# A change to a kernel

A Trainium2 kernel in Tile for eight cores. Each change is traced through the code before it is run; then its result is given, and at the end why.

## The inputs

From the reference program:

~~~python
D_MODEL = 1024
BATCH = 1
SEQ = 256
DEPTH = 2
CHUNK = 64
MIX_WIDTH = D_MODEL
N_MIXERS = 4
GROUP_WIDTH = MIX_WIDTH // N_MIXERS
POOL_WINDOWS = (2, 4, 8, 16)
POOL_GROUP = GROUP_WIDTH // len(POOL_WINDOWS)
SGU_HEADS = 4
SGU_BLOCK = 128
SGU_HEAD_DIM = GROUP_WIDTH // SGU_HEADS
LRU_BLOCKS = 4
LRU_BLOCK_DIM = GROUP_WIDTH // LRU_BLOCKS
CONV_WIDTH = 4
LRU_C = 8.0
HGRN_HEADS = 4
HGRN_HEAD_DIM = GROUP_WIDTH // HGRN_HEADS
N_IN_SLICES = 9
IN_WIDTH = N_IN_SLICES * GROUP_WIDTH
D_FF = 7 * D_MODEL // 2
N_EXPERTS = 8
TOP_K = 2
N_DENSE = (DEPTH + 1) // 2
N_MOE = DEPTH // 2
EPS = 1e-6
MIN_FORGET = 1e-30
kernel_name = 'hybrid_stream_block'
~~~

The reference program's inputs, by name, type and shape, before any split over the cores:

~~~text
x: bfloat16 [1, 256, 1024]
c: bfloat16 [1, 1024]
w_mod: bfloat16 [2, 1024, 6144]
b_mod: bfloat16 [2, 6144]
norm_mix: bfloat16 [2, 1024]
norm_ffn: bfloat16 [2, 1024]
norm_final: bfloat16 [1024]
w_in: bfloat16 [2, 1024, 2304]
w_out: bfloat16 [2, 1024, 1024]
pool_w: bfloat16 [2, 4, 64, 64]
pool_scale: bfloat16 [2, 256]
pool_out_norm: bfloat16 [2, 256]
sgu_ws: bfloat16 [2, 4, 128, 128]
sgu_b: bfloat16 [2, 4, 128]
sgu_out_norm: bfloat16 [2, 256]
conv_w: bfloat16 [2, 4, 256]
conv_b: bfloat16 [2, 256]
lru_wa: bfloat16 [2, 4, 64, 64]
lru_ba: bfloat16 [2, 256]
lru_wx: bfloat16 [2, 4, 64, 64]
lru_bx: bfloat16 [2, 256]
lru_lambda: bfloat16 [2, 256]
lru_out_norm: bfloat16 [2, 256]
hgrn_gamma: bfloat16 [2, 256]
hgrn_out_norm: bfloat16 [2, 256]
ffn_w1: bfloat16 [1, 1024, 3584]
ffn_w3: bfloat16 [1, 1024, 3584]
ffn_w2: bfloat16 [1, 3584, 1024]
router_w: bfloat16 [1, 1024, 8]
router_b: bfloat16 [1, 8]
moe_w1: bfloat16 [1, 8, 1024, 3584]
moe_w3: bfloat16 [1, 8, 1024, 3584]
moe_w2: bfloat16 [1, 8, 3584, 1024]
~~~

## The kernel

This version passes the check below. Lines that stand in the diff are not repeated here, as marked.

~~~python
import numpy as np
import ml_dtypes
import concourse.bass as bass
import concourse.tile as tile
from concourse import mybir
BF = mybir.dt.bfloat16
F32 = mybir.dt.float32
AF = mybir.ActivationFunctionType
OP = mybir.AluOpType
G8 = [list(range(8))]
H4 = ("core_a", "core_b")
A8 = ("core_a", "core_b", "hbm")
EPS = 1e-6
def input_shard_spec():
    return {
        "w_mod": (None, None, A8),
        "b_mod": (None, A8),
        "w_out": (None, None, A8),
        "pool_w": (None, H4, None, None),
        "pool_scale": (None, H4),
        "sgu_ws": (None, H4, None, None),
        "sgu_b": (None, H4, None),
        "conv_w": (None, None, H4),
        "conv_b": (None, H4),
        "lru_wa": (None, H4, None, None),
        "lru_ba": (None, H4),
        "lru_wx": (None, H4, None, None),
        "lru_bx": (None, H4),
        "lru_lambda": (None, H4),
        "hgrn_gamma": (None, H4),
        "ffn_w1": (None, None, A8),
        "ffn_w3": (None, None, A8),
        "ffn_w2": (None, A8, None),
        "moe_w1": (None, A8, None, None),
        "moe_w3": (None, A8, None, None),
        "moe_w2": (None, A8, None, None),
    }
def _tables():
    bf = ml_dtypes.bfloat16
    ident = np.eye(128, dtype=np.float32)
    pool = np.zeros((4, 128, 2, 256), np.float32)
    for g, win in enumerate((2, 4, 8, 16)):
        for t in range(256):
            n = min(t + 1, win)
            for s in range(t - n + 1, t + 1):
                pool[g, s % 128, s // 128, t] += 1.0 / n
            pool[g, t % 128, t // 128, t] -= 1.0
    s = np.arange(32)[:, None]
    t = np.arange(32)[None, :]
    m6 = np.zeros((128, 6, 32), np.float32)
    lv = [(s == t)]
    for L in (1, 2, 4, 8, 16):
        lv.append((s // (2 * L) == t // (2 * L)) & (s % (2 * L) < L) & (t % (2 * L) >= L))
    for i, m in enumerate(lv):
        m6[:, i, :] = np.tile(m.astype(np.float32), (4, 1))
    s = np.arange(128)[:, None]
    t = np.arange(128)[None, :]
    m2 = np.zeros((128, 2, 128), np.float32)
    for i, L in enumerate((32, 64)):
        m2[:, i, :] = (s // (2 * L) == t // (2 * L)) & (s % (2 * L) < L) & (t % (2 * L) >= L)
    qm = np.zeros((128, 4, 32), np.float32)
    for p in range(128):
        qm[p, p // 32, :] = 1.0
    tri = (s <= t).astype(np.float32)
    blk = (s // 64 == t // 64).astype(np.float32) / 256.0
    sel = np.zeros((128, 128), np.float32)
# ... lines 67 to 74 stand in the diff
    nc = tc.nc
    V, S, PE, GP, SP = nc.vector, nc.scalar, nc.tensor, nc.gpsimd, nc.sync
    out = outs[0]
    cnp, pnp = _tables()
# ... lines 79 to 85 stand in the diff
            return pool.tile(shape, dt, name=name, tag=name, **kw)
        S.preload_act_table_set("exp_and_others")
        sp_pid = SP.partition_id()
        sp_h = SP.snap(sp_pid // 2)
        v_pid = V.partition_id()
        v_h = V.snap(v_pid // 2)
        v_j = V.snap(v_pid % 2)
        xt = t_("xt", [128, 2, 1024], BF, cst)
        SP.dma_start(out=xt[:], in_=ins["x"][0].rearrange("(b p) d -> p b d", p=128))
        cw = cnp.shape[1]
        con = t_("con", [128, cw], BF, cst)
        S.dma_start(out=con[:], in_=ctab[:, :])
        o = 0
        ident = con[:, 0:128]; o = 128
        m6 = con[:, o:o + 192].rearrange("p (l t) -> p l t", l=6); o += 192
        m2 = con[:, o:o + 256].rearrange("p (l t) -> p l t", l=2); o += 256
        qm = con[:, o:o + 128].rearrange("p (q t) -> p q t", q=4); o += 128
# ... lines 103 to 136 stand in the diff
        def small(name, shape, src, eng, dt=BF):
            tl = t_(name, shape, dt, cst)
            eng.dma_start(out=tl[:], in_=src, allow_slow_non_contiguous=True) if False else eng.dma_start(out=tl[:], in_=src)
            return tl
        bmod = small("bmod", [128, 2, 6], ins["b_mod"][:, :].rearrange("l (m p) -> p l m", p=128), S)
        nmix = small("nmix", [128, 2, 8], ins["norm_mix"][:, :].rearrange("l (k p) -> p l k", p=128), S)
        nffn = small("nffn", [128, 2, 8], ins["norm_ffn"][:, :].rearrange("l (k p) -> p l k", p=128), S)
        nfin = small("nfin", [128, 8], ins["norm_final"][:].rearrange("(k p) -> p k", p=128), S)
        pw = small("pw", [64, 2, 64], ins["pool_w"][:, 0].rearrange("l i j -> i l j"), GP)
        psc = small("psc", [64, 2], ins["pool_scale"][:, :].rearrange("l c -> c l"), GP)
        ws = small("ws", [128, 2, 128], ins["sgu_ws"][:, 0].rearrange("l t s -> t l s"), GP)
        sgb = small("sgb", [1, 2, 128], ins["sgu_b"][:, 0:1].rearrange("l o t -> o l t"), GP)
        gain = t_("gain", [128, 2, 8], BF, cst)
        for m, nme in enumerate(("pool_out_norm", "sgu_out_norm", "lru_out_norm", "hgrn_out_norm")):
            for l in range(2):
                GP.dma_start(out=gain[(m % 2) * 64:(m % 2) * 64 + 64, l, m // 2::2],
                             in_=ins[nme][l].rearrange("(h q) -> q h", q=64))
        cvw = t_("cvw", [64, 2, 4], BF, cst)
        for l in range(2):
            GP.dma_start(out=cvw[:, l, :], in_=ins["conv_w"][l].rearrange("k c -> c k"))
        cvb = t_("cvb", [128, 2], BF, cst)
        for hf in range(2):
            GP.dma_start(out=cvb[hf * 64:hf * 64 + 64, :], in_=ins["conv_b"][:, :].rearrange("l c -> c l"))
        wax = t_("wax", [64, 2, 128], BF, cst)
        GP.dma_start(out=wax[:, :, 0:64], in_=ins["lru_wa"][:, 0].rearrange("l i j -> i l j"))
        GP.dma_start(out=wax[:, :, 64:128], in_=ins["lru_wx"][:, 0].rearrange("l i j -> i l j"))
        bax = t_("bax", [128, 2], BF, cst)
        GP.dma_start(out=bax[0:64, :], in_=ins["lru_ba"][:, :].rearrange("l c -> c l"))
        GP.dma_start(out=bax[64:128, :], in_=ins["lru_bx"][:, :].rearrange("l c -> c l"))
        lam = small("lam", [64, 2], ins["lru_lambda"][:, :].rearrange("l c -> c l"), GP)
        gam = small("gam", [64, 2], ins["hgrn_gamma"][:, :].rearrange("l c -> c l"), GP)
        rw = small("rw", [128, 8, 8], ins["router_w"][0].rearrange("(k p) e -> p k e", p=128), GP)
# ... lines 169 to 183 stand in the diff
        V.memset(onesk[:], 1.0 / 1024)
        ones64 = t_("ones64", [128, 64], BF, cst)
        V.memset(ones64[:], 1.0 / 64)
        xpad = t_("xpad", [64, 259], BF, cst)
        V.memset(xpad[:, 0:3], 0.0)
        RS1 = t_("RS1", [128, 256], BF, cst)
        V.memset(RS1[64:128, :], 1.0)
        onef = t_("onef", [128, 256], F32, cst)
        V.memset(onef[:], 1.0)
        def rsq(dst, src, tmp):
            S.activation(tmp, src, AF.Ln, bias=EPS)
            S.activation(dst, tmp, AF.Exp, scale=-0.5)
        def sil2(dst, th, x):
            V.scalar_tensor_tensor(dst, th, 1.0, x, OP.add, OP.mult)
        lamf = t_("lamf", [64, 2], F32, cst)
        V.tensor_copy(lamf[:], lam[:])
        la = t_("la", [64, 2], F32, cst)
        V.scalar_tensor_tensor(la[:], lamf[:], -1.0, lamf[:], OP.mult, OP.min)
        S.activation(la[:], la[:], AF.Exp)
        S.activation(la[:], la[:], AF.Ln, bias=1.0)
        V.tensor_scalar(lamf[:], lamf[:], 0.0, None, OP.min)
        c2 = t_("c2", [64, 2], F32, cst)
        V.tensor_sub(c2[:], lamf[:], la[:])
        V.tensor_scalar(c2[:], c2[:], 4.0, None, OP.mult)
        c16 = t_("c16", [64, 2], F32, cst)
        V.tensor_scalar(c16[:], c2[:], 2.0, None, OP.mult)
        baxh = t_("baxh", [128, 2], F32, cst)
        V.tensor_scalar(baxh[:], bax[:], 0.5, None, OP.mult)
        cvbf = t_("cvbf", [128, 2], F32, cst)
        V.tensor_copy(cvbf[:], cvb[:])
        pscf = t_("pscf", [64, 2], F32, cst)
        V.tensor_copy(pscf[:], psc[:])
        lbt = t_("lbt", [64, 1], F32, cst)
        V.tensor_sub(lbt[:], gam[:, 1:2], gam[:, 0:1])
        S.activation(lbt[:], lbt[:], AF.Tanh, scale=0.5)
        hc = t_("hc", [128, 4], F32, cst)
        V.tensor_scalar(hc[64:128, 0:1], lbt[:], -0.25, 0.25, OP.mult, OP.add)
        V.tensor_scalar(hc[64:128, 1:2], lbt[:], 0.25, 0.75, OP.mult, OP.add)
        V.tensor_scalar(hc[64:128, 2:3], lbt[:], 0.125, -0.125, OP.mult, OP.add)
        V.tensor_scalar(hc[64:128, 3:4], lbt[:], -0.125, 0.125, OP.mult, OP.add)
        cvwf = t_("cvwf", [64, 2, 4], F32, cst)
        V.tensor_copy(cvwf[:], cvw[:])
        cdg = t_("cdg", [64, 2, 4, 128], BF, cst)
        for l in range(2):
            for k in range(4):
                V.tensor_scalar(cdg[:, l, k, :], dup[0:64, :], cvwf[:, l, k:k + 1], None, OP.mult)
        wsT = t_("wsT", [128, 2, 128], BF, cst)
        for l in range(2):
            p_ = pp.tile([128, 1024], BF, name="psb", tag="ps")
            PE.transpose(p_[:, 0:128], ws[:, l, :], ident)
            V.tensor_mul(wsT[:, l, :], p_[:, 0:128], tri)
        xall = t_("xall", [128, 8, 256], BF, wk)
        for q in range(2):
            p_ = pp.tile([128, 1024], BF, name="psb", tag="ps")
            for kk in range(4):
                for b in range(2):
                    k = q * 4 + kk
                    PE.transpose(p_[:, kk * 256 + b * 128: kk * 256 + (b + 1) * 128], xt[:, b, k * 128:(k + 1) * 128], ident)
            V.tensor_copy(xall[:, q * 4:(q + 1) * 4, :], p_[:].rearrange("p (k t) -> p k t", k=4))
        xown = t_("xown", [128, 256], F32, cst)
        V.tensor_copy(xown[:], xall[:, bass.ds(v_pid, 1), :].rearrange("p o t -> p (o t)"))
        cps = pp.tile([128, 1024], BF, name="psb", tag="ps")
        PE.transpose(cps[:, 0:8], c8[:], ident[0:8, 0:8])
        cth = t_("cth", [128, 8], F32, cst)
        S.activation(cth[:], cps[:, 0:8], AF.Tanh, scale=0.5)
        cact = t_("cact", [128, 8], BF, cst)
        sil2(cact[:], cth[:], cps[:, 0:8])
        def collective(dst, src, repeat=None, rearrange=None, reduce=None):
            kw = dict(repeat=repeat) if repeat else (dict(rearrange=rearrange) if rearrange else dict(reduce=reduce, op=OP.add))
            with tc.collective(replica_groups=G8, shared_outs=[dst], shared_ins=[src] if reduce else [], sems=1) as cc:
                (r,) = cc.sems
                n = cc.remote_dma_broadcast_einops(dst, src, remote_sem=r, **kw)
                cc.wait_inc(r, n, acquire=[dst], acquire_for_writing=[src] if reduce else [])
        def do_mod(l, w):
            mp = ps()
            for m in range(6):
                for k in range(8):
                    PE.matmul(mp[:, m:m + 1], w[:, k, m * 128:(m + 1) * 128], cact[:, k:k + 1], start=(k == 0), stop=(k == 7))
            mo = t_(f"mo{l}", [128, 6], F32, cst)
            V.scalar_tensor_tensor(mo[:], mp[:, 0:6], 0.5, bmod[:, l, :], OP.mult, OP.add)
            mc = t_(f"mc{l}", [128, 8, 6], F32, cst)
            collective(mc[:], mo[:], repeat="R p m -> S p R m")
            mcf = mc[:].rearrange("p r m -> p (r m)")
            gc = t_(f"gc{l}", [128, 2, 8], F32, cst)
            V.scalar_tensor_tensor(gc[:, 0, :], mcf[:, 8:16], 1.0, nmix[:, l, :], OP.add, OP.mult)
# ... lines 269 to 283 stand in the diff
            for k in range(8):
                PE.matmul(p_[:, 0:256], onesk[:], sq[:, k, :], start=(k == 0), stop=(k == 7))
            r = t_("rstd", [128, 256], BF)
            rl = t_("rl", [128, 256])
            rsq(r[:], p_[:, 0:256], rl[:])
            return r
        def norm_h(src, gcol, shcol):
            r = rms_bcast(src, "n")
            h = t_("h", [128, 8, 256], BF)
            xr = t_("xr", [128, 8, 256], BF)
            for k in range(8):
                V.tensor_mul(xr[:, k, :], src[:, k, :], r[:])
                if k % 2 == 0:
                    S.activation(h[:, k, :], xr[:, k, :], AF.Identity, bias=shcol[:, k:k + 1], scale=gcol[:, k:k + 1])
                else:
                    V.tensor_scalar(h[:, k, :], xr[:, k, :], gcol[:, k:k + 1], shcol[:, k:k + 1], OP.mult, OP.add)
            return h
        def share_x():
            xs = t_("xs", [128, 256], BF)
            V.tensor_copy(xs[:], xown[:])
# ... lines 304 to 314 stand in the diff
                p_ = ps()
                for k in range(8):
                    PE.matmul(p_[:, 0:256], wf[:, k, i * 128:(i + 1) * 128], h[:, k, :], start=(k == 0), stop=(k == 7))
                return p_
            psC = feat(2)
            psB = feat(1)
            psT = []
            for b in range(2):
                p_ = ps()
                for k in range(8):
                    PE.matmul(p_[:, 0:384], h[:, k, b * 128:(b + 1) * 128], wtk[:, k, :], start=(k == 0), stop=(k == 7))
                psT.append(p_)
            psA = feat(0)
            y2 = t_("y2", [128, 2, 256], BF)
            tok = t_("tok", [128, 2, 128], BF)
            for b in range(2):
                S.copy(tok[:, b, :], psT[b][:, 256:384])
            S.preload_act_table_set("gelu_apprx_tanh_and_others")
            thC = t_("thC", [128, 256])
            S.activation(thC[:], psC[:, 0:256], AF.Tanh, scale=0.5)
            S.copy(xpad[:, 3:259], psB[0:64, 0:256])
            thg = t_("thg", [128, 256])
            S.activation(thg[64:128, :], psB[64:128, 0:256], AF.Tanh, scale=0.5)
            uu = t_("uu", [128, 256])
            S.activation(uu[:], psA[:, 0:256], AF.Gelu_apprx_tanh)
            vf = t_("vf", [128, 2, 256])
            for b in range(2):
                S.activation(vf[:, b, :], psT[b][:, 0:256], AF.Gelu_apprx_tanh)
            psX = ps()
            for k in range(4):
                PE.matmul(psX[:, 0:256], cdg[:, l, k, :], xpad[:, k:k + 256], start=(k == 0), stop=(k == 3))
            xc2 = t_("xc2", [128, 256])
            S.activation(xc2[64:128, :], psX[64:128, 0:256], AF.Identity, bias=cvbf[64:128, l:l + 1])
            xcb = t_("xcb", [64, 256], BF)
            V.tensor_scalar(xcb[:], psX[0:64, 0:256], cvbf[0:64, l:l + 1], None, OP.add)
            psG = ps()
            PE.matmul(psG[:, 0:256], wax[:, l, :], xcb[:], start=True, stop=True)
            thG = t_("thG", [128, 256])
            S.activation(thG[:], psG[:, 0:256], AF.Tanh, scale=0.5, bias=baxh[:, l:l + 1])
            S.preload_act_table_set("natural_log_exp_and_others")
            q2 = t_("q2", [64, 256])
            sil2(q2[:], thC[0:64, :], psC[0:64, 0:256])
            Fc = t_("Fc", [64, 256])
            kk = t_("kk", [64, 256])
            if l == 0:
                V.tensor_scalar(kk[:], thC[64:128, :], -0.25, 0.25, OP.mult, OP.add)
                V.tensor_scalar(Fc[:], thC[64:128, :], 0.5, 0.5, OP.mult, OP.add)
            else:
                V.tensor_scalar(Fc[:], thC[64:128, :], hc[64:128, 0:1], hc[64:128, 1:2], OP.mult, OP.add)
                V.tensor_scalar(kk[:], thC[64:128, :], hc[64:128, 2:3], hc[64:128, 3:4], OP.mult, OP.add)
            V.tensor_scalar(Fc[:], Fc[:], 1e-30, None, OP.max)
            Bc = t_("Bc", [64, 256])
# ... lines 367 to 374 stand in the diff
                for b in range(2):
                    for qd in range(4):
                        c0 = b * 128 + qd * 32
                        PE.matmul(pS[qd * 32:qd * 32 + 32, idx, b, :], lh[:, c0:c0 + 32], rh[:, c0:c0 + 32], start=True, stop=True)
            diag(0, kb, qb)
            ps2 = ps()
            p2 = ps2[:].rearrange("p (l b t) -> p l b t", l=2, b=2)
            ps3 = ps()
            L = 1
            idx = 1
            while L <= 128:
                QK = wk.tile([64, 256], BF, name="QK", tag="QK", bufs=3)
                def vw(tl):
                    return tl[:].rearrange("p (n s l) -> p n s l", s=2, l=L)
                nb = 128 // L
                V.tensor_mul(vw(QK)[:, :, 0, :], vw(kk)[:, :, 0, :], vw(Bc)[:, :, 0, :])
                V.tensor_mul(vw(QK)[:, :, 1, :], vw(q2)[:, :, 1, :], vw(Fc)[:, :, 1, :])
                if L < 128:
                    V.tensor_mul(vw(Bc)[:, :, 0, :], vw(Bc)[:, :, 0, :], vw(Fc)[:, :, 1, L - 1:L].to_broadcast([64, nb, L]))
                    V.tensor_mul(vw(Fc)[:, :, 1, :], vw(Fc)[:, :, 1, :], vw(Fc)[:, :, 0, L - 1:L].to_broadcast([64, nb, L]))
                if L <= 16:
                    diag(idx, QK, QK)
                elif L <= 64:
                    for b in range(2):
                        PE.matmul(p2[:, 0 if L == 32 else 1, b, :], QK[:, b * 128:(b + 1) * 128], QK[:, b * 128:(b + 1) * 128], start=True, stop=True)
                else:
                    PE.matmul(ps3[:, 0:128], QK[:, 0:128], QK[:, 128:256], start=True, stop=True)
                idx += 1
                L *= 2
            sm = t_("sm", [128, 6, 2, 32])
            V.tensor_mul(sm[:], pS, m6.unsqueeze(2).to_broadcast([128, 6, 2, 32]))
            sr = t_("sr", [128, 2, 32])
            V.tensor_reduce(sr[:], sm[:].rearrange("p l b t -> p b t l"), mybir.AxisListType.X, OP.add)
            Sd = t_("Sd", [128, 2, 4, 32], BF)
            for b in range(2):
# ... lines 410 to 415 stand in the diff
            for b in range(2):
                oo = psO[64:128, b * 128:(b + 1) * 128]
                vt = tok[:, b, 64:128]
                PE.matmul(oo, vt, s2[:, 0, b, :], start=True, stop=False)
                PE.matmul(oo, vt, s2[:, 1, b, :], start=False, stop=False)
                if b == 1:
                    PE.matmul(oo, tok[:, 0, 64:128], s3[:], start=False, stop=False)
                PE.matmul(oo, vt, Sd[:, b].rearrange("p q t -> p (q t)"), start=False, stop=True)
            sqo = t_("sqo", [128, 256], BF)
            S.activation(sqo[64:128, :], psO[64:128, 0:256], AF.Square)
            psN = ps()
            PE.matmul(psN[64:128, 0:256], ones64[64:128, :], sqo[64:128, :], start=True, stop=True)
            rso = t_("rso", [128, 256])
            rsq(rso[64:128, :], psN[64:128, 0:256], rso[64:128, :])
            sg = t_("sg", [128, 256])
# ... lines 431 to 470 stand in the diff
            collective(yg[:], ysd[:], repeat="R p t -> S p R t")
            sq = t_("sq", [128, 8, 256], BF)
            for r in range(8):
                if r % 2 == 0:
                    V.tensor_mul(sq[:, r, :], yg[:, r, :], yg[:, r, :])
                else:
                    S.activation(sq[:, r, :], yg[:, r, :], AF.Square)
            RS0 = t_("RS0", [128, 256], BF)
            for j in range(2):
                p_ = ps()
                for hh_ in range(4):
                    PE.matmul(p_[:, 0:256], blk, sq[:, 2 * hh_ + j, :], start=(hh_ == 0), stop=(hh_ == 3))
                if j == 0:
                    rl = t_("rl", [128, 256])
                    rsq(RS0[:], p_[:, 0:256], rl[:])
                else:
                    rl = t_("rl2", [64, 256])
                    rsq(RS1[0:64, :], p_[0:64, 0:256], rl[:])
            ys = t_("xr", [128, 8, 256], BF)
            psY = ps()
            for r in range(8):
                V.tensor_mul(ys[:, r, :], yg[:, r, :], (RS0 if r % 2 == 0 else RS1)[:])
                PE.matmul(psY[:, 0:256], wos[:, r, :], ys[:, r, :], start=(r == 0), stop=(r == 7))
            V.scalar_tensor_tensor(xown[:], psY[:, 0:256], go[:, 0:1], xown[:], OP.mult, OP.add)
            return share_x()
        def reduce_add(part, go):
            fo = t_("fo", [128, 256], BF)
# ... lines 498 to 509 stand in the diff
            for k in range(8):
                PE.matmul(p1[0:112, 0:256], f1[:, k, f * 112:(f + 1) * 112], h[:, k, :], start=(k == 0), stop=(k == 7))
            for k in range(8):
                PE.matmul(p3[0:112, 0:256], f3[:, k, f * 112:(f + 1) * 112], h[:, k, :], start=(k == 0), stop=(k == 7))
            s_ = wk.tile([128, 256], BF, name="sil", tag="sil", bufs=2)
            S.activation(s_[0:112, :], p1[0:112, 0:256], AF.Silu)
            V.tensor_mul(hid[:, f, :], p3[0:112, 0:256], s_[0:112, :])
        part = t_("yg", [128, 8, 256], BF)
        for d in range(8):
            p_ = ps()
            for f in range(4):
# ... lines 521 to 532 stand in the diff
            for k in range(8):
                PE.matmul(pl[:, 0:8], h[:, k, b * 128:(b + 1) * 128], rw[:, k, :], start=False, stop=(k == 7))
            lg = wk.tile([128, 8], F32, name="lg", tag="lg", bufs=2)
            V.tensor_copy(lg[:], pl[:, 0:8])
            mx = wk.tile([128, 8], F32, name="mx", tag="mx", bufs=2)
            V.max(mx[:], lg[:])
            lo = wk.tile([128, 4], F32, name="lo", tag="lo", bufs=2)
            V.tensor_copy(lo[:, 0:1], lg[:, bass.ds(v_pid, 1)])
            V.tensor_add(lo[:, 1:2], mx[:, 0:1], mx[:, 1:2])
# ... lines 542 to 581 stand in the diff
        nff = t_("nff", [128, 8], F32, cst)
        V.tensor_copy(nff[:], nfin[:])
        fin = t_("h", [128, 8, 256], BF)
        for k in range(8):
            V.scalar_tensor_tensor(fin[:, k, :], xa[:, k, :], nff[:, k:k + 1], r[:], OP.mult, OP.mult)
        ot = wk.tile([128, 2, 1024], BF, name="ot", tag="yg")
        for b in range(2):
            p_ = pp.tile([128, 1024], BF, name="psb", tag="ps")
            for k in range(8):
                PE.transpose(p_[:, k * 128:(k + 1) * 128], fin[:, k, b * 128:(b + 1) * 128], ident)
            (V.tensor_copy if b else S.copy)(ot[:, b, :], p_[:])
            SP.dma_start(out=out[0, b * 128:(b + 1) * 128, :], in_=ot[:, b, :])
~~~

## The check

Each version is built for the chip and then run in the instruction-level simulator with its race detector on. The run must end, and the outputs must be finite and agree with the reference within bounds. A version can fail by a data race, a semaphore race, a deadlock, NaN or inf, wrong values, a read of memory that it has not written, or a refusal by the build. The simulator fills memory that was never written with NaN and refuses most reads of bytes that still belong to an earlier tile. Tile gives a tile its slot at its first write; tiles of one tag take their slots in the order in which the code first writes them, while other ready work may be reordered; a deadlock over slots is found when the kernel is built.

## Change 1, to the kernel above

~~~diff
--- before.py
+++ after.py
@@ -67,8 +67,9 @@
     sel[np.arange(128), np.arange(128)] = 1.0
     dup = np.concatenate([np.eye(64), np.eye(64)], 1)
     dup = np.concatenate([dup, dup], 0)
+    iot = np.tile(np.arange(1, 257, dtype=np.float32)[None, :], (128, 1))
     consts = np.concatenate(
-        [ident, m6.reshape(128, -1), m2.reshape(128, -1), qm.reshape(128, -1), tri, blk, dup], axis=1
+        [ident, m6.reshape(128, -1), m2.reshape(128, -1), qm.reshape(128, -1), tri, blk, dup, iot], axis=1
     )
     return consts.astype(bf), pool.astype(bf)
 def kernel(tc, ins, outs):
@@ -79,7 +80,8 @@
     ctab = nc.inline_tensor(cnp, name="ctab")
     ptab = nc.inline_tensor(pnp, name="ptab")
     with tc.sbuf_pool(name="cst", bufs=1) as cst, tc.sbuf_pool(name="wk", bufs=1) as wk, \
-            tc.sbuf_pool(name="wt", bufs=1) as wp, tc.psum_pool(name="ps", bufs=8) as pp:
+            tc.sbuf_pool(name="wt", bufs=1) as wp, tc.psum_pool(name="ps", bufs=8) as pp, \
+            tc.manual_schedule(engines={mybir.EngineType.Activation}):
         def ps(p=128, n=256, dt=F32, name="ps"):
             return pp.tile([128, 512], F32, name=name, tag="ps")
         def t_(name, shape, dt=F32, pool=wk, **kw):
@@ -103,34 +105,43 @@
         tri = con[:, o:o + 128]; o += 128
         blk = con[:, o:o + 128]; o += 128
         dup = con[:, o:o + 128]; o += 128
+        iot = con[:, o:o + 256]; o += 256
         def wtile(name, shape, tag, bufs=1):
             return wp.tile(shape, BF, name=name, tag=tag, bufs=bufs)
-        wmod = []
+        gate = [None]
+        NB = 11
+        def ld(out_, in_):
+            d = SP.dma_start(out=out_, in_=in_)
+            if gate[0] is not None:
+                tc.add_manual_dep(d.ins, gate[0].ins.name,
+                                  mybir.DependencyInfo(mybir.DependencyClass.Sync, mybir.DependencyReason.DATA),
+                                  reason="pace the weight loads")
+            return d
         def load_mod(l):
             w = wtile(f"wm{l}", [128, 8, 768], "wm")
             v = ins["w_mod"][l].rearrange("(k p) n -> p k n", p=128)
             for q in range(2):
-                SP.dma_start(out=w[:, :, q * 384:(q + 1) * 384], in_=v[:, :, q * 384:(q + 1) * 384])
+                ld(w[:, :, q * 384:(q + 1) * 384], v[:, :, q * 384:(q + 1) * 384])
             return w
         c8 = t_("c8", [8, 128], BF, cst)
         S.dma_start(out=c8[:], in_=ins["c"][0].rearrange("(k p) -> k p", p=128))
         wm0 = load_mod(0)
         FS = {"pg": 4, "pu": 1, "px": 3, "dg": 8, "dq": 5, "dfz": 6}
         def load_win(l):
-            wf = wtile(f"wf{l}", [128, 8, 384], "wf", 2)
-            wtk = wtile(f"wtk{l}", [128, 8, 384], "wtk", 2)
+            wf = wtile(f"wf{l}", [128, 8, 384], "wf", 1)
+            wtk = wtile(f"wtk{l}", [128, 8, 384], "wtk", 1)
             v = ins["w_in"][l].rearrange("(k p) n -> p k n", p=128)
             for i, nme in ((4, "dq"), (5, "dfz"), (2, "px"), (3, "dg"), (0, "pg"), (1, "pu")):
-                SP.dma_start(out=wf[:, :, i * 64:(i + 1) * 64], in_=v[:, :, bass.ds(FS[nme] * 256 + sp_h * 64, 64)])
-            SP.dma_start(out=wtk[:, :, 0:256], in_=v[:, :, 512:768])
-            SP.dma_start(out=wtk[:, :, 256:320], in_=v[:, :, bass.ds(sp_h * 64, 64)])
-            SP.dma_start(out=wtk[:, :, 320:384], in_=v[:, :, bass.ds(7 * 256 + sp_h * 64, 64)])
+                ld(wf[:, :, i * 64:(i + 1) * 64], v[:, :, bass.ds(FS[nme] * 256 + sp_h * 64, 64)])
+            ld(wtk[:, :, 0:256], v[:, :, 512:768])
+            ld(wtk[:, :, 256:320], v[:, :, bass.ds(sp_h * 64, 64)])
+            ld(wtk[:, :, 320:384], v[:, :, bass.ds(7 * 256 + sp_h * 64, 64)])
             return wf, wtk
         def load_wout(l):
-            w = wtile(f"wo{l}", [128, 8, 128], "wo", 2)
+            w = wtile(f"wo{l}", [128, 8, 128], "wo", 1)
             v = ins["w_out"][l].rearrange("(m h q) n -> m q h n", m=4, q=64)
             for m in range(4):
-                SP.dma_start(out=w[(m % 2) * 64:(m % 2) * 64 + 64, m // 2::2, :], in_=v[m])
+                ld(w[(m % 2) * 64:(m % 2) * 64 + 64, m // 2::2, :], v[m])
             return w
         win0 = load_win(0)
         wo0 = load_wout(0)
@@ -169,15 +180,6 @@
         rb = small("rb", [1, 8], ins["router_b"][:, :], GP)
         pm = t_("pm", [128, 2, 256], BF, cst)
         SP.dma_start(out=pm[:], in_=ptab[bass.ds(sp_h, 1)].rearrange("o p b t -> p (o b) t"))
-        wm1 = load_mod(1)
-        f1 = wtile("f1", [128, 8, 448], "mw", 9)
-        f3 = wtile("f3", [128, 8, 448], "mw", 9)
-        f2 = wtile("f2", [112, 4, 1024], "mw", 9)
-        SP.dma_start(out=f1[:], in_=ins["ffn_w1"][0].rearrange("(k p) n -> p k n", p=128))
-        SP.dma_start(out=f3[:], in_=ins["ffn_w3"][0].rearrange("(k p) n -> p k n", p=128))
-        SP.dma_start(out=f2[:], in_=ins["ffn_w2"][0].rearrange("(f p) n -> p f n", p=112))
-        win1 = load_win(1)
-        wo1 = load_wout(1)
         ones = t_("ones", [128, 128], BF, cst)
         V.memset(ones[:], 1.0)
         onesk = t_("onesk", [128, 128], BF, cst)
@@ -269,15 +271,17 @@
             V.scalar_tensor_tensor(gc[:, 1, :], mcf[:, 32:40], 1.0, nffn[:, l, :], OP.add, OP.mult)
             go = t_(f"go{l}", [128, 2], F32, cst)
             V.tensor_copy(go[:, 0:1], mcf[:, bass.ds(v_pid + 16, 1)])
-            V.tensor_copy(go[:, 1:2], mcf[:, bass.ds(v_pid + 40, 1)])
-            return mcf, gc, go
+            gi = V.tensor_copy(go[:, 1:2], mcf[:, bass.ds(v_pid + 40, 1)])
+            return mcf, gc, go, gi
         mod = [None, None]
         mod[0] = do_mod(0, wm0)
         def rms_bcast(src, name):
             sq = t_("sq", [128, 8, 256], BF)
             for k in range(8):
                 if k % 2 == 0:
-                    V.tensor_mul(sq[:, k, :], src[:, k, :], src[:, k, :])
+                    i_ = V.tensor_mul(sq[:, k, :], src[:, k, :], src[:, k, :])
+                    if k == 0:
+                        gate[0] = i_
                 else:
                     S.activation(sq[:, k, :], src[:, k, :], AF.Square)
             p_ = ps()
@@ -304,11 +308,14 @@
             xa = t_("xall", [128, 8, 256], BF)
             collective(xa[:], xs[:], repeat="R p t -> S p R t")
             return xa
+        hook = [None]
         def mixers(l, xa, win, wo):
             wf, wtk = win
-            mcf, gc, go = mod[l]
+            mcf, gc, go, _ = mod[l]
             S.preload_act_table_set("natural_log_exp_and_others")
             h = norm_h(xa, gc[:, 0, :], mcf[:, 0:8])
+            if hook[0] is not None:
+                hook[0]()
             wos = t_("wos", [128, 8, 128], BF)
             V.tensor_mul(wos[:], wo[:], gain[:, l, :].unsqueeze(2).to_broadcast([128, 8, 128]))
             def feat(i):
@@ -367,8 +374,8 @@
             GP.memset(Bc[:], 1.0)
             qb = t_("qb", [64, 256], BF)
             kb = t_("kb", [64, 256], BF)
-            S.copy(qb[:], q2[:])
-            S.copy(kb[:], kk[:])
+            V.tensor_copy(qb[:], q2[:])
+            V.tensor_copy(kb[:], kk[:])
             psS = ps()
             pS = psS[:, 0:384].rearrange("p (l b t) -> p l b t", l=6, b=2)
             def diag(idx, lh, rh):
@@ -410,6 +417,40 @@
                 V.tensor_mul(Sd[:, b], qm, sr[:, b, :].unsqueeze(1).to_broadcast([128, 4, 32]))
             s2 = t_("s2", [128, 2, 2, 128], BF)
             V.tensor_mul(s2[:], p2, m2.unsqueeze(2).to_broadcast([128, 2, 2, 128]))
+            aa = t_("aa", [64, 256])
+            S.activation(aa[:], thG[0:64, :], AF.Exp, scale=c2[:, l:l + 1], bias=c2[:, l:l + 1])
+            st = t_("st", [64, 256])
+            S.activation(st[:], thG[0:64, :], AF.Exp, scale=c16[:, l:l + 1], bias=c16[:, l:l + 1])
+            V.tensor_scalar(st[:], st[:], 1.0, 1.0, OP.min, OP.subtract)
+            S.activation(st[:], st[:], AF.Ln, scale=-0.25, bias=1e-37)
+            S.activation(st[:], st[:], AF.Exp, scale=0.5)
+            gx = t_("gx", [64, 256])
+            sil2(gx[:], thG[64:128, :], xc2[64:128, :])
+            V.tensor_mul(gx[:], gx[:], st[:])
+            hh = t_("hh", [64, 256])
+            V.tensor_tensor_scan(hh[:], aa[:], gx[:], 0.0, OP.mult, OP.add)
+            V.tensor_mul(y2[0:64, 1, :], uu[0:64, :], hh[:])
+            vn = t_("vn", [128, 2, 64], BF)
+            psZ = ps()
+            for b in range(2):
+                bs = wk.tile([128, 6], F32, name="bs", tag="bs", bufs=2)
+                V.bn_stats(bs[:], vf[:, b, :])
+                mv = wk.tile([128, 2], F32, name="mv", tag="mv", bufs=2)
+                V.bn_aggr(mv[:], bs[:])
+                rsq(mv[:, 1:2], mv[:, 1:2], mv[:, 1:2])
+                V.tensor_scalar(vn[:, b, :], vf[:, b, bass.ds(v_h * 64, 64)], mv[:, 0:1], mv[:, 1:2], OP.subtract, OP.mult)
+                zz = psZ[64:128, b * 128:(b + 1) * 128]
+                PE.matmul(zz, ones[0:1, 0:64], sgb[:, l, :], start=True, stop=False)
+                PE.matmul(zz, vn[:, b, :], wsT[:, l, :], start=False, stop=True)
+            V.tensor_mul(y2[64:128, 0, :], uu[64:128, :], psZ[64:128, 0:256])
+            psD = ps()
+            for b in range(2):
+                PE.matmul(psD[0:64, 0:256], tok[:, b, 0:64], pm[:, b, :], start=(b == 0), stop=(b == 1))
+            dT = t_("dT", [64, 256], BF)
+            S.copy(dT[:], psD[0:64, 0:256])
+            psP = ps()
+            PE.matmul(psP[0:64, 0:256], pw[:, l, :], dT[:], start=True, stop=True)
+            S.activation(y2[0:64, 0, :], psP[0:64, 0:256], AF.Identity, scale=pscf[:, l:l + 1])
             s3 = t_("s3", [128, 128], BF)
             S.copy(s3[:], ps3[:, 0:128])
             psO = ps()
@@ -431,40 +472,6 @@
             sil2(sg[64:128, :], thg[64:128, :], psB[64:128, 0:256])
             V.tensor_mul(sg[64:128, :], sg[64:128, :], rso[64:128, :])
             V.scalar_tensor_tensor(y2[64:128, 1, :], psO[64:128, 0:256], 0.5, sg[64:128, :], OP.mult, OP.mult)
-            aa = t_("aa", [64, 256])
-            S.activation(aa[:], thG[0:64, :], AF.Exp, scale=c2[:, l:l + 1], bias=c2[:, l:l + 1])
-            st = t_("st", [64, 256])
-            S.activation(st[:], thG[0:64, :], AF.Exp, scale=c16[:, l:l + 1], bias=c16[:, l:l + 1])
-            V.tensor_scalar(st[:], st[:], 1.0, 1.0, OP.min, OP.subtract)
-            S.activation(st[:], st[:], AF.Ln, scale=-0.25, bias=1e-37)
-            S.activation(st[:], st[:], AF.Exp, scale=0.5)
-            gx = t_("gx", [64, 256])
-            sil2(gx[:], thG[64:128, :], xc2[64:128, :])
-            V.tensor_mul(gx[:], gx[:], st[:])
-            hh = t_("hh", [64, 256])
-            V.tensor_tensor_scan(hh[:], aa[:], gx[:], 0.0, OP.mult, OP.add)
-            V.tensor_mul(y2[0:64, 1, :], uu[0:64, :], hh[:])
-            vn = t_("vn", [128, 2, 64], BF)
-            psZ = ps()
-            for b in range(2):
-                bs = wk.tile([128, 6], F32, name="bs", tag="bs", bufs=2)
-                V.bn_stats(bs[:], vf[:, b, :])
-                mv = wk.tile([128, 2], F32, name="mv", tag="mv", bufs=2)
-                V.bn_aggr(mv[:], bs[:])
-                rsq(mv[:, 1:2], mv[:, 1:2], mv[:, 1:2])
-                V.tensor_scalar(vn[:, b, :], vf[:, b, bass.ds(v_h * 64, 64)], mv[:, 0:1], mv[:, 1:2], OP.subtract, OP.mult)
-                zz = psZ[64:128, b * 128:(b + 1) * 128]
-                PE.matmul(zz, ones[0:1, 0:64], sgb[:, l, :], start=True, stop=False)
-                PE.matmul(zz, vn[:, b, :], wsT[:, l, :], start=False, stop=True)
-            V.tensor_mul(y2[64:128, 0, :], uu[64:128, :], psZ[64:128, 0:256])
-            psD = ps()
-            for b in range(2):
-                PE.matmul(psD[0:64, 0:256], tok[:, b, 0:64], pm[:, b, :], start=(b == 0), stop=(b == 1))
-            dT = t_("dT", [64, 256], BF)
-            S.copy(dT[:], psD[0:64, 0:256])
-            psP = ps()
-            PE.matmul(psP[0:64, 0:256], pw[:, l, :], dT[:], start=True, stop=True)
-            S.activation(y2[0:64, 0, :], psP[0:64, 0:256], AF.Identity, scale=pscf[:, l:l + 1])
             ysd = t_("ysd", [128, 256], BF)
             V.tensor_copy(ysd[:], y2[:, bass.ds(v_j, 1), :].rearrange("p o t -> p (o t)"))
             yg = t_("yg", [128, 8, 256], BF)
@@ -498,12 +505,35 @@
             collective(fo[:], part[:], reduce="R p S t -> S p t")
             V.scalar_tensor_tensor(xown[:], fo[:], go[:, 1:2], xown[:], OP.mult, OP.add)
             return share_x()
+        gate[0] = mod[0][3]
+        f1 = wtile("f1", [128, 8, 448], "mw", NB)
+        f3 = wtile("f3", [128, 8, 448], "mw", NB)
+        f2 = wtile("f2", [112, 4, 1024], "mw", NB)
+        ld(f1[:], ins["ffn_w1"][0].rearrange("(k p) n -> p k n", p=128))
+        ld(f3[:], ins["ffn_w3"][0].rearrange("(k p) n -> p k n", p=128))
+        ld(f2[:], ins["ffn_w2"][0].rearrange("(f p) n -> p f n", p=112))
+        wm1 = load_mod(1)
         xa = mixers(0, xall, win0, wo0)
-        mod[1] = do_mod(1, wm1)
-        mcf, gc, go = mod[0]
+        mcf, gc, go, _ = mod[0]
         S.preload_act_table_set("natural_log_exp_and_others")
         h = norm_h(xa, gc[:, 1, :], mcf[:, 24:32])
         S.preload_act_table_set("silu_and_others")
+        win1 = load_win(1)
+        wo1 = load_wout(1)
+        moe = []
+        def load_moe():
+            i = len(moe)
+            if i < 14:
+                w = wp.tile([128, 8, 512], BF, name=f"mw{i}", tag="mw", bufs=NB)
+                q = i // 2
+                ld(w[:], ins["moe_w1" if i % 2 == 0 else "moe_w3"][0, 0].rearrange("(k p) n -> p k n", p=128)[:, :, q * 512:(q + 1) * 512])
+            else:
+                w = wp.tile([128, 14, 256], BF, name=f"mw{i}", tag="mw", bufs=NB)
+                q, fh = (i - 14) // 2, (i - 14) % 2
+                ld(w[:], ins["moe_w2"][0, 0].rearrange("(f p) n -> p f n", p=128)[:, fh * 14:(fh + 1) * 14, q * 256:(q + 1) * 256])
+            moe.append(w)
+        load_moe()
+        mod[1] = do_mod(1, wm1)
         hid = t_("hid0", [112, 4, 256], BF)
         for f in range(4):
             p1, p3 = ps(), ps()
@@ -521,12 +551,14 @@
                 PE.matmul(p_[:, 0:256], f2[:, f, d * 128:(d + 1) * 128], hid[:, f, :], start=(f == 0), stop=(f == 3))
             (V.tensor_copy if d % 2 else S.copy)(part[:, d, :], p_[:, 0:256])
         xa = reduce_add(part, go)
+        hook[0] = lambda: [load_moe() for _ in range(6)]
         xa = mixers(1, xa, win1, wo1)
-        mcf, gc, go = mod[1]
+        mcf, gc, go, _ = mod[1]
         S.preload_act_table_set("natural_log_exp_and_others")
         h = norm_h(xa, gc[:, 1, :], mcf[:, 24:32])
         S.preload_act_table_set("silu_and_others")
-        cmb = t_("cmb", [128, 2], BF)
+        cmb = t_("cmb", [128, 2], F32)
+        mk = t_("mk", [128, 2], BF)
         for b in range(2):
             pl = ps()
             PE.matmul(pl[:, 0:8], ones[0:1, :], rb[:], start=True, stop=False)
@@ -542,40 +574,90 @@
             V.scalar_tensor_tensor(lo[:, 2:3], lo[:, 0:1], 2.0, lo[:, 1:2], OP.mult, OP.subtract)
             S.activation(lo[:, 2:3], lo[:, 2:3], AF.Tanh, scale=0.5)
             V.tensor_scalar(lo[:, 2:3], lo[:, 2:3], 0.5, 0.5, OP.mult, OP.add)
-            V.scalar_tensor_tensor(cmb[:, b:b + 1], lo[:, 0:1], mx[:, 1:2], lo[:, 2:3], OP.is_ge, OP.mult)
-        cb = t_("cb", [128, 256], BF)
-        pcb = ps()
+            V.tensor_copy(cmb[:, b:b + 1], lo[:, 2:3])
+            V.tensor_tensor(mk[:, b:b + 1], lo[:, 0:1], mx[:, 1:2], OP.is_ge)
+        for _ in range(22 - len(moe)):
+            load_moe()
+        I32 = mybir.dt.int32
+        pr = ps()
+        PE.matmul(pr[:, 0:1], tri, mk[:, 0:1], start=True, stop=True)
+        PE.matmul(pr[:, 1:2], tri, mk[:, 1:2], start=True, stop=False)
+        PE.matmul(pr[:, 1:2], ones[:], mk[:, 0:1], start=False, stop=True)
+        PE.matmul(pr[0:1, 2:3], ones[:, 0:1], mk[:, 0:1], start=True, stop=False)
+        PE.matmul(pr[0:1, 2:3], ones[:, 0:1], mk[:, 1:2], start=False, stop=True)
+        cnt = t_("cnt", [1, 1], I32, cst)
+        V.tensor_scalar(cnt[:], pr[0:1, 2:3], 1.0, None, OP.max)
+        n_pe = PE.value_load(cnt[0:1, 0:1], min_val=1, max_val=256)
+        n_s = S.value_load(cnt[0:1, 0:1], min_val=1, max_val=256)
+        n_v = V.value_load(cnt[0:1, 0:1], min_val=1, max_val=256)
+        rpe, rs_, rv = PE.shape_register(0), S.shape_register(0), V.shape_register(0)
+        PE.move_shape([rpe], [[(1, n_pe)]])
+        S.move_shape([rs_], [[(1, n_s)]])
+        V.move_shape([rv], [[(1, n_v)]])
+        rk = t_("rk", [128, 2], F32, cst)
+        V.tensor_mul(rk[:], pr[:, 0:2], mk[:])
+        Pm = t_("Pm", [128, 2, 256], BF)
+        Pw = t_("Pw", [128, 2, 256], BF)
         for b in range(2):
-            PE.matmul(pcb[:, b * 128:(b + 1) * 128], cmb[:, b:b + 1].to_broadcast([128, 128]), ident, start=True, stop=True)
-        V.tensor_copy(cb[:], pcb[:, 0:256])
+            V.tensor_scalar(Pm[:, b, :], iot, rk[:, b:b + 1], None, OP.is_equal)
+            V.tensor_scalar(Pw[:, b, :], Pm[:, b, :], cmb[:, b:b + 1], None, OP.mult)
+        htok = wk.tile([128, 2, 1024], BF, name="htok", tag="sq")
+        for b in range(2):
+            p_ = pp.tile([128, 1024], BF, name="psb", tag="ps")
+            for k in range(8):
+                PE.transpose(p_[:, k * 128:(k + 1) * 128], h[:, k, b * 128:(b + 1) * 128], ident)
+            (V.tensor_copy if b else S.copy)(htok[:, b, :], p_[:])
+        hg = wk.tile([128, 8, 256], BF, name="hg", tag="xall")
+        for kp in range(4):
+            p_ = ps()
+            for kk_ in range(2):
+                k = kp * 2 + kk_
+                for b in range(2):
+                    PE.matmul(p_[:, kk_ * 256:kk_ * 256 + 256], htok[:, b, k * 128:(k + 1) * 128], Pm[:, b, :], start=(b == 0), stop=(b == 1))
+            (V.tensor_copy if kp % 2 else S.copy)(hg[:, 2 * kp:2 * kp + 2, :], p_[:].rearrange("p (k t) -> p k t", k=2))
+        Cm = t_("Cm", [128, 2, 256], BF)
+        p_ = pp.tile([128, 1024], BF, name="psb", tag="ps")
+        for hf in range(2):
+            for b in range(2):
+                PE.transpose(p_[:, hf * 256 + b * 128:hf * 256 + (b + 1) * 128], Pw[:, b, hf * 128:(hf + 1) * 128], ident)
+        V.tensor_copy(Cm[:], p_[:, 0:512].rearrange("p (h t) -> p h t", h=2))
+        yf = wk.tile([128, 8, 256], BF, name="yf", tag="xr")
+        GP.memset(yf[:], 0.0)
         hid = t_("hid1", [128, 28, 256], BF)
-        NB = 9
         for q in range(7):
-            w1 = wp.tile([128, 8, 512], BF, name="mw", tag="mw", bufs=NB)
-            w3 = wp.tile([128, 8, 512], BF, name="mw", tag="mw", bufs=NB)
-            SP.dma_start(out=w1[:], in_=ins["moe_w1"][0, 0].rearrange("(k p) n -> p k n", p=128)[:, :, q * 512:(q + 1) * 512])
-            SP.dma_start(out=w3[:], in_=ins["moe_w3"][0, 0].rearrange("(k p) n -> p k n", p=128)[:, :, q * 512:(q + 1) * 512])
+            w1, w3 = moe[2 * q], moe[2 * q + 1]
             for ff in range(4):
                 p1, p3 = ps(), ps()
                 for k in range(8):
-                    PE.matmul(p1[:, 0:256], w1[:, k, ff * 128:(ff + 1) * 128], h[:, k, :], start=(k == 0), stop=(k == 7))
+                    PE.matmul(p1[:, 0:256].shape_from_register(rpe), w1[:, k, ff * 128:(ff + 1) * 128], hg[:, k, :].shape_from_register(rpe), start=(k == 0), stop=(k == 7))
                 for k in range(8):
-                    PE.matmul(p3[:, 0:256], w3[:, k, ff * 128:(ff + 1) * 128], h[:, k, :], start=(k == 0), stop=(k == 7))
+                    PE.matmul(p3[:, 0:256].shape_from_register(rpe), w3[:, k, ff * 128:(ff + 1) * 128], hg[:, k, :].shape_from_register(rpe), start=(k == 0), stop=(k == 7))
                 s_ = wk.tile([128, 256], BF, name="sil", tag="sil", bufs=2)
                 S.activation(s_[:], p1[:, 0:256], AF.Silu)
-                V.tensor_mul(s_[:], s_[:], cb[:])
                 V.tensor_mul(hid[:, q * 4 + ff, :], p3[:, 0:256], s_[:])
-        part = t_("yg", [128, 8, 256], BF)
-        w2 = []
-        for q in range(7):
-            w = wp.tile([128, 4, 1024], BF, name="mw", tag="mw", bufs=NB)
-            SP.dma_start(out=w[:], in_=ins["moe_w2"][0, 0].rearrange("(f p) n -> p f n", p=128)[:, q * 4:(q + 1) * 4, :])
-            w2.append(w)
         for d in range(8):
             p_ = ps()
             for f in range(28):
-                PE.matmul(p_[:, 0:256], w2[f // 4][:, f % 4, d * 128:(d + 1) * 128], hid[:, f, :], start=(f == 0), stop=(f == 27))
-            (V.tensor_copy if d % 2 else S.copy)(part[:, d, :], p_[:, 0:256])
+                w = moe[14 + (d // 2) * 2 + f // 14]
+                PE.matmul(p_[:, 0:256].shape_from_register(rpe), w[:, f % 14, (d % 2) * 128:(d % 2) * 128 + 128], hid[:, f, :].shape_from_register(rpe), start=(f == 0), stop=(f == 27))
+            if d % 2:
+                V.tensor_copy(yf[:, d, :].shape_from_register(rv), p_[:, 0:256].shape_from_register(rv))
+            else:
+                S.activation(yf[:, d, :].shape_from_register(rs_), p_[:, 0:256].shape_from_register(rs_), AF.Copy)
+        yt = wk.tile([128, 2, 1024], BF, name="yt", tag="sq")
+        for hf in range(2):
+            p_ = pp.tile([128, 1024], BF, name="psb", tag="ps")
+            for d in range(8):
+                PE.transpose(p_[:, d * 128:(d + 1) * 128], yf[:, d, hf * 128:(hf + 1) * 128], ident)
+            (V.tensor_copy if hf else S.copy)(yt[:, hf, :], p_[:])
+        part = t_("yg", [128, 8, 256], BF)
+        for dp in range(4):
+            p_ = ps()
+            for dd in range(2):
+                d = dp * 2 + dd
+                for hf in range(2):
+                    PE.matmul(p_[:, dd * 256:dd * 256 + 256], yt[:, hf, d * 128:(d + 1) * 128], Cm[:, hf, :], start=(hf == 0), stop=(hf == 1))
+            (V.tensor_copy if dp % 2 else S.copy)(part[:, 2 * dp:2 * dp + 2, :], p_[:].rearrange("p (k t) -> p k t", k=2))
         xa = reduce_add(part, go)
         S.preload_act_table_set("natural_log_exp_and_others")
         r = rms_bcast(xa, "f")
~~~

### Trace

1. Hunks in order.
- `_tables`: a row of 1..256 joins `consts`; `con` widens by 256 columns.
- Context: `tc.manual_schedule` for Activation.
- Loads go through `ld`, with a dependency on `gate[0]`. `wf`, `wtk` and `wo` fall to one buffer; `mw` rises from 9 to 11.
- The early `wm1`, `f1`, `f3`, `f2`, `win1`, `wo1` loads move later.
- `do_mod` returns `gi`; `rms_bcast` sets the gate; `mixers` gets `hook`.
- `qb` and `kb` are copied on VectorE; the LRU, SGU and pool block moves ahead of `s3`.
- MoE: router masks, count, shape registers, gather `Pm`, `hg`, compact expert, scatter through `Cm`.

2. Is the index table exact? `consts.astype(bf)` stores 1..256, and bf16 with eight significant bits holds every integer to 256. The offset `iot = con[:, o:o + 256]` follows `dup`, in the order of the concatenation. Width is 128+192+256+128+128+128+128+256 = 1344, and `cw = cnp.shape[1]` follows it. Exact.

3. Do the single weight buffers jam? `wm1` takes the slot of `wm0`, whose readers are the matmuls of `do_mod(0, wm0)`, issued earlier. `load_win(1)` and `load_wout(1)` stand after `mixers(0, ...)`, the last reader of `wf0`, `wtk0` and `wo0`. The gates are `gi` and then the first `V.tensor_mul` of a norm, none of which needs the load it holds back. No cycle appears.

4. The `mw` ring: `f1`, `f3`, `f2` are tiles 0 to 2, and moe 0..7 fill slots to 11. Moe 8 needs a release among the ffn tiles, which `reduce_add` follows. One tile is loaded before `do_mod(1)`, six by `hook`, then `22 - 7 = 15`. Moe 11 needs moe 0, read at q=0. Middle trip q=3 reads moe 6 and 7; last trip q=6 reads moe 12 and 13, whose slots come from moe 1 and 2, freed after q=0 and q=1. Moe 21 needs moe 10, read at q=5. Weight consumption proceeds in load order up to moe 13. The down loop at d=0 reads 14 and 15, at d=7 reads 20 and 21. No slot waits on a later reader.

5. Activation in program order: could PSUM slots lock against it? In `mixers`, `psC, psB, psT0, psT1, psA, psX, psG, psS` are eight. `ps2` needs the ninth; its candidate `psC` is freed by `q2`, which needs only `thC`. `ps3`'s need is met once `psT` is freed by `vf`, written before. `psB` alone lives to `sg`, and the later tiles `psZ, psD, psP, psO, psN` find others free. ACT's moved items read `thG`, `st`, `mv`, `psD`, `psP`, all produced without anything later on ACT. It does not close on itself.

6. Space. The `wt` pool: 11·8192 + 12288 + 6144 + 6144 + 2048 = 116736 bytes. The printed `cst` tiles come to about 18 KB (xt 4096, con 2688, cdg 2048, pm 1024, onef 1024, xown 1024 and small ones). The `wk` tags: five of 4096 (xall, h, xr, sq, yg), hid1 14336, hid0 2048, wos 2048, vf 2048, and the rest, about 75 KB with Pm, Pw and Cm. The sum is near 209,500 to 211,000 bytes against about 212,992 (208 KiB, as the Trainium skill's SBUF page has it). It seems to fit, narrowly.

7. Router arithmetic. `pr[:, 0:1]` starts and stops; `pr[:, 1:2]` then starts, clearing bits of the bank as the skill's PSUM page says, but the first group is complete. Column 2 likewise opens after column 1 closed. With `tri` as s<=t, the result is an inclusive rank; block 1 adds all of block 0 through `ones`. `rk` multiplies by the mask, so unselected rows get 0 and match no value of `iot`. `cmb` and `rk` are fp32 scalars. Counts to 256 accumulate in fp32. `cnt` clamps to at least 1, and int32 feeds three `value_load`s. Sound.

8. Gather and scatter. `hg` gets two groups of 256 columns per bank, the first closed before the second opens, and all 512 columns are read after being written. `Cm` is the transpose of `Pw`, 512 bf16 columns written and read. `htok` in tag `sq`, `hg` in `xall`, `yf` in `xr`: the earlier holders (`sq`, `xa`, `xr` of `norm_h`) have had their last reads, while `h` remains in its own tag until `htok`. `yf` is zeroed by `GP.memset(yf[:], 0.0)`, so its columns past n are written before the transposes read all of it.

9. The expert loop. Which columns of `p1` are written? `PE.matmul(p1[:, 0:256].shape_from_register(rpe), ...)`, with `PE.move_shape([rpe], [[(1, n_pe)]])`, writes n columns. n is the number of tokens picking this core's expert. With top 2 of 8 and 256 tokens the mean is 64, so on ordinary data n is well below 256. Say n=64: columns 0..63 of `p1` and `p3` are written.
The next readers are `S.activation(s_[:], p1[:, 0:256], AF.Silu)` and `V.tensor_mul(hid[:, q * 4 + ff, :], p3[:, 0:256], s_[:])`. Neither carries a shape register, so both read columns 0..255, and 64..255 were not written for this tile.

10. What do those columns hold? Tag `ps` has eight slots, cycled through the whole kernel, so at q=0, ff=0 the slot of `p1` carries an earlier tile, such as a transpose output or `hg` gather result. Nothing fills `p1`: no memset, and the skill's PSUM page says `first_mm` clears bits and not data. Columns 64..255 therefore still hold another tile's bytes, and the check refuses such a read. Would the values have mattered? `hid[:, f, :].shape_from_register(rpe)` reads only n columns downstream, so the tail would be harmless numerically, but the read itself happens. The down projection avoids the same trap: its copies use `rv` and `rs_` on both sides.

11. Remaining places. Both operands of each register-shaped matmul use `rpe`, so their counts agree. `gate` pacing after routing uses an existing norm instruction. `GP.memset` touches SBUF only.

12. Weighing: the narrow space sum is a possible refusal, and unseen builder rules for shape registers cannot be judged. The Silu read of `p1[:, 0:256]` after an n-column write occurs at the first expert step on any core where n is below 256, on every schedule. The forecast is a stop there, at a read of bytes still belonging to an earlier PSUM tile.

Verdict before the run: it reads memory that it has not written, or goes out of bounds (chance of passing: 24 in 100).

### Result

The version read memory that it had not written, or went out of bounds.

~~~text
concourse.bass_interp.WorkerFailure: Worker process crashed during simulation: 1 (exit code 1), 2 (exit code 1), 3 (exit code 1), 4 (exit code 1), 5 (exit code 1), 6 (exit code 1), 7 (exit code 1), 8 (exit code 1)
Worker 1 raised RuntimeError: Attempt to read data for psum tensor ps_1559 (id: 74) accessed memory that's potentially conflicting with
- ps_1039 (line 86, id: 47)
- ps_1225 (line 86, id: 55)
~~~

## Trying a fix

Steps 9 and 10 found it: `ps_1559` is likely `p1`, whose unwritten tail still belongs to `ps_1039` and `ps_1225`. `p3` has the same gap before `V.tensor_mul`, whose `in1` takes no register shape, so with the readers left 256 wide both tiles need all 256 columns written beforehand.

~~~diff
--- before.py
+++ after.py
@@ -629,4 +629,6 @@
             for ff in range(4):
                 p1, p3 = ps(), ps()
+                V.memset(p1[:, 0:256], 0.0)
+                V.memset(p3[:, 0:256], 0.0)
                 for k in range(8):
                     PE.matmul(p1[:, 0:256].shape_from_register(rpe), w1[:, k, ff * 128:(ff + 1) * 128], hg[:, k, :].shape_from_register(rpe), start=(k == 0), stop=(k == 7))
~~~

VectorE gives both tiles 256 owned, finite columns; the matmuls overwrite the first n, and the full-width Silu and product find zeros behind them. The first matmul starts its group, so it overwrites rather than adds. No space is added. New are two first writes per trip in the `ps` ring, in code order, with every holder released by earlier readers. The scatter and last collective have not run yet and remain the main risk. Chance of passing: 77 in 100.

The patched version passed the check.

The run confirms that filling both tiles removes the refused read; the patched version was not run on a chip. It bears out `p1` or `p3`, not `p1` in particular, and no printed run shows that `in1` "takes no register shape"; the code shows only that the operands of this product carry none. The patch cures the refused read by writing the columns that it covers, and by the code it changes no value of the output. `Silu` and the product stay 256 wide, as in the change, and each pair of tiles gets two more writes, which its matmuls follow.

## Why change 1 failed

The check sets the rule: the simulator refuses most reads of bytes that still belong to an earlier tile. The earlier kernel had the same full-width `Silu` read, but its expert matmuls wrote all 256 columns. Narrowing the writes while the readers stayed wide took that cover away.

On a chip (not run) only the checker objects, by the code: the tail of `hid` is finite or not, but the down matmuls read `hid[:, f, :].shape_from_register(rpe)`, columns stay separate, and the copies into the zeroed `yf` carry `rv` or `rs_`.

The trace in hindsight. The forecast was right. Steps 9 and 10 decided it, and what they rest on holds: n columns written, 256 read, and no fill between. Recounted, 1344 table columns, 116736 bytes of weights, 15 remaining loads and the slot partners of moe 11 and moe 21 all hold. Step 10's earlier holder, "such as a transpose output or `hg` gather result", was a wrong guess: the message names `ps_1039` and `ps_1225`, transposes use the name `psb`, and a gather result fills all 512 columns of its bank on all 128 partitions, which would leave no second tile to name. Simulation started, so the build found room and no slot deadlock; the router arithmetic and scatter are supported by the patched version's run.

To carry over. When a matmul's output is narrowed by a shape register, check that every reader of that PSUM tile reads only columns that were written, for example by carrying the same count, or that the remaining columns it reads are written first.
